# A change to a kernel

A Trainium2 kernel in Tile for eight cores. Each change is traced through the code before it is run; then its result is given, and at the end why.

## The inputs

From the reference program:

~~~python
D_MODEL = 2048
BATCH = 1
SEQ = 256
DEPTH = 1
PLE_DIM = 256
R_HEADS = 16
R_HEAD = 64
R_WIDTH = R_HEADS * R_HEAD
DECAY_LORA = 64
AAA_LORA = 64
GATE_LORA = 160
R_GN_EPS = 64e-5
RWKV_COLS = 3 * R_WIDTH + DECAY_LORA + AAA_LORA + GATE_LORA
M_HEADS = 8
M_QK = 64
M_V = 128
M_WIDTH = M_HEADS * M_V
CONV_K = 4
CHUNK = 128
M_NORM_EPS = 1e-6
MLSTM_COLS = 2 * M_HEADS * M_QK + 2 * M_WIDTH + 2 * M_HEADS
GATE_COLS = 2 * D_MODEL
IN_COLS = RWKV_COLS + MLSTM_COLS + GATE_COLS
N_GROUPS = 4
EXPERTS_PER_GROUP = 8
N_EXPERTS = N_GROUPS * EXPERTS_PER_GROUP
TOP_K = 2
D_EXPERT = 512
MOE_BLOCK = 128
LN_EPS = 1e-5
ALPHA = (2 * DEPTH) ** 0.25
BETA = (8 * DEPTH) ** -0.25
kernel_name = 'hybrid_rwkv7_mlstm_hmoe_block'
F32 = jnp.float32
~~~

The reference program's inputs, by name, type and shape, before any split over the cores:

~~~text
x: bfloat16 [1, 256, 2048]
p: bfloat16 [1, 1, 256, 256]
w_in: bfloat16 [1, 2048, 10544]
mu_shift: bfloat16 [1, 3360]
w0: bfloat16 [1, 1024]
w_w2: bfloat16 [1, 64, 1024]
a0: bfloat16 [1, 1024]
w_a2: bfloat16 [1, 64, 1024]
w_g2: bfloat16 [1, 160, 1024]
k_k: bfloat16 [1, 1024]
k_a: bfloat16 [1, 1024]
r_k: bfloat16 [1, 16, 64]
lnx_w: bfloat16 [1, 1024]
lnx_b: bfloat16 [1, 1024]
conv_w: bfloat16 [1, 4, 1024]
conv_b: bfloat16 [1, 1024]
i_bias: bfloat16 [1, 8]
f_bias: bfloat16 [1, 8]
mh_w: bfloat16 [1, 1024]
b_gate: bfloat16 [1, 4096]
w_br: bfloat16 [1, 1024, 2048]
w_bm: bfloat16 [1, 1024, 2048]
w_out: bfloat16 [1, 2048, 2048]
ln1_w: bfloat16 [1, 2048]
ln1_b: bfloat16 [1, 2048]
w_rg: bfloat16 [1, 2048, 4]
b_rg: bfloat16 [1, 4]
w_re: bfloat16 [1, 2048, 32]
b_re: bfloat16 [1, 32]
w_gate: bfloat16 [1, 32, 2048, 512]
w_up: bfloat16 [1, 32, 2048, 512]
w_down: bfloat16 [1, 32, 512, 2048]
w_pg: bfloat16 [1, 2048, 2048]
w_ple: bfloat16 [1, 256, 2048]
ln2_w: bfloat16 [1, 2048]
ln2_b: bfloat16 [1, 2048]
~~~

## The kernel

This version passes the check below. Parts that the changes do not touch are left out, as marked.

~~~python
import math
import contextlib
import concourse.bass as bass
import concourse.tile as tile
from concourse import mybir
F32 = mybir.dt.float32
BF = mybir.dt.bfloat16
U8 = mybir.dt.uint8
I32 = mybir.dt.int32
ACT = mybir.ActivationFunctionType
ALU = mybir.AluOpType
AX = ("core_a", "core_b", "hbm")
RG = [list(range(8))]
ALPHA = 2.0 ** 0.25
CDEC = 0.5 * math.exp(-0.5)
CAP = 64
NR = 17
def input_shard_spec():
    return {
        "w_w2": (None, None, AX), "w_a2": (None, None, AX), "w_g2": (None, None, AX),
        "w0": (None, AX), "a0": (None, AX), "k_k": (None, AX), "k_a": (None, AX),
        "lnx_w": (None, AX), "lnx_b": (None, AX), "r_k": (None, AX, None),
        "i_bias": (None, AX), "f_bias": (None, AX), "mh_w": (None, AX),
        "w_br": (None, None, AX), "w_bm": (None, None, AX), "w_out": (None, None, AX),
        "w_pg": (None, None, AX), "w_ple": (None, None, AX),
        "w_gate": (None, AX, None, None), "w_up": (None, AX, None, None),
        "w_down": (None, AX, None, None),
    }
def kernel(tc, ins, outs):
    nc = tc.nc
    V, S, G, PE, SY = nc.vector, nc.scalar, nc.gpsimd, nc.tensor, nc.sync
# ... lines 32 to 36 left out
    with es:
        P = es.enter_context(tc.sbuf_pool(name="pers", bufs=1))
        RW = es.enter_context(tc.sbuf_pool(name="ring", bufs=11))
        PS = es.enter_context(tc.psum_pool(name="ps", bufs=4))
        QS = es.enter_context(tc.psum_pool(name="qs", bufs=2))
        GS = es.enter_context(tc.psum_pool(name="gs", bufs=2))
        esA = contextlib.ExitStack()
        W = esA.enter_context(tc.sbuf_pool(name="stage1", bufs=1))
        W2 = esA.enter_context(tc.sbuf_pool(name="stage1r", bufs=2))
        _n = [0]
        def ps(shape, dt=F32, pool=None):
            _n[0] += 1
            if pool is not None:
                return pool.tile(shape, dt, tag="q", name=f"ps{_n[0]}")
            return PS.tile(shape, dt, tag="ps", name=f"ps{_n[0]}")
        def sb(shape, dt, name, pool=P, tag=None):
            if tag:
                return pool.tile(shape, dt, name=name, tag=tag)
            return pool.tile(shape, dt, name=name)
        moe_ring = [None, 0]
        def ring(n=4096):
            _n[0] += 1
            if moe_ring[0] is not None:
                c = moe_ring[1]
                moe_ring[1] += 1
                if c in (10, 11, 22, 23):
                    return moe_ring[0].tile([128, n], BF, tag="w2", name=f"rw{_n[0]}")
            return RW.tile([128, n], BF, tag="w", name=f"rw{_n[0]}")
        def tt(out, a, b, op, eng=V):
            return eng.tensor_tensor(out=out, in0=a, in1=b, op=op)
        def ts(out, a, s1, s2, o0, o1=None, eng=V):
            if o1 is None:
                return eng.tensor_scalar(out=out, in0=a, scalar1=s1, scalar2=None, op0=o0)
            return eng.tensor_scalar(out=out, in0=a, scalar1=s1, scalar2=s2, op0=o0, op1=o1)
        def stt(out, a, s, b, o0, o1):
            return V.scalar_tensor_tensor(out=out, in0=a, scalar=s, in1=b, op0=o0, op1=o1)
        def act(out, in_, func, bias=None, scale=None):
            kw = {}
            if bias is not None:
                kw["bias"] = bias
            if scale is not None:
                kw["scale"] = scale
            return S.activation(out=out, in_=in_, func=func, **kw)
        def mm(out, lhsT, rhs, start, stop):
            PE.matmul(out, lhsT, rhs, start=start, stop=stop)
        nhalf = sb([128, 4], F32, "nhalf")
        V.memset(nhalf[:], -0.5)
        def rsqrt(name, out, x, n, eps, op=ALU.add, pool=None):
            xe = sb([128, n], F32, name + "xe", pool or W)
            ts(xe[:], x, eps, None, op)
            return tt(out, xe[:], nhalf[:, 0:n], ALU.pow, G)
        w_in = ins["w_in"]
        warm = sb([128, 4], F32, "warm")
        act(warm[:], nhalf[:], ACT.Tanh)
        idn = sb([128, 128], BF, "idn")
        G.memset(idn[:], 1.0)
        G.affine_select(out=idn[:], in_=idn[:], pattern=[[-1, 128]], compare_op=ALU.is_equal, fill=0.0, base=0, channel_multiplier=1)
        io_t = sb([128, 256], I32, "io_t", W)
        io_s = sb([128, 128], I32, "io_s", W, tag="t_ios")
# ... lines 96 to 114 left out
        G.dma_start(out=prow2[4:5, :].rearrange("k (a c) -> k a c", a=2), in_=ins["conv_b"][:, :].rearrange("k (a b) -> k a b", a=2)[:, :, ds(pid_g * 64, 64)])
        G.dma_start(out=prow2[5:6, :], in_=ins["r_k"][0].rearrange("h k -> (h k)").unsqueeze(0))
        for q in range(2):
            G.dma_start(out=prow2[6 + 2 * q:8 + 2 * q, :], in_=ins["b_gate"][0, ds(pid_g * 256 + 2048 * q, 256)].rearrange("(j c) -> j c", j=2))
# ... lines 119 to 124 left out
        def rowb(name, src, n):
            t = sb([128, n], BF, name)
            G.dma_start(out=t[:], in_=src.partition_broadcast(128))
            return t
        mhw = rowb("mhw", ins["mh_w"][0, :], 128)
        lnxw = rowb("lnxw", ins["lnx_w"][0, :], 128)
        lnxb = rowb("lnxb", ins["lnx_b"][0, :], 128)
        def wcols(dst, col, n, q=4):
            for j in range(0, 16, q):
                SY.dma_start(out=dst[:, j:j + q, :], in_=w_in[0, j * 128:(j + q) * 128, ds(col, n)].rearrange("(j p) c -> p j c", p=128))
        LW = 288
        wgi = sb([128, 16, 65], BF, "wgi", W)
# ... lines 137 to 161 left out
        for q in range(2):
            r_ = ring()[:].rearrange("p (j c) -> p j c", c=256)
            wg.append(r_)
        for q in (1, 0):
            wcols(wg[q], pid * 256 + 6448 + 2048 * q, 256, 4)
# ... lines 167 to 184 left out
        for jg in range(4):
            for t in range(2):
# ... lines 187 to 189 left out
                (V.tensor_copy if t else S.copy)(out=xT[:, 4 * jg:4 * jg + 4, t * 128:(t + 1) * 128], in_=p[:])
        iot2 = sb([128, 256], F32, "iot")
        iot = iot2[:, 0:128]
        bits = sb([1, 4], F32, "bits")
        for e in range(4):
            V.memset(bits[:, e:e + 1], float(1 << e))
        ios = sb([128, 128], F32, "ios", W, tag="t_io2")
        V.tensor_copy(out=iot2[:], in_=io_t[:])
        V.tensor_copy(out=ios[:], in_=io_s[:])
        idf = sb([128, 128], F32, "idf")
# ... lines 200 to 219 left out
        msk = sb([128, 2, 128], U8, "msk", W)
        stt(msk[:, 0, :], xr[:], 1.0, ltm[:], ALU.is_equal, ALU.mult)
        ts(msk[:, 1, :], kx[:], 1.0, None, ALU.is_equal)
        stp = sb([128, 3, 128], BF, "stp", W)
        for q in range(3):
# ... lines 225 to 228 left out
        MT0 = sb([128, 2, 2, 128], BF, "MT0", W)
        V.tensor_copy(out=MM0[:].rearrange("p c h t -> p (c h) t"), in_=idn[:].unsqueeze(1).to_broadcast([128, 4, 128]))
        V.tensor_copy(out=MT0[:].rearrange("p c h t -> p (c h) t"), in_=idn[:].unsqueeze(1).to_broadcast([128, 4, 128]))
        ET = sb([128, 2, 3, 2, 128], BF, "ET", W)
        T3 = sb([128, 2, 3, 2, 128], BF, "T3", W)
        KR = sb([128, 2, 2, 2, 128], BF, "KR", W)
# ... lines 235 to 237 left out
        def busy(n, after):
            p = ps([128, 512], pool=QS)
            with tc.issue_after(after.ins):
                for _ in range(n):
                    mm(p[:], idn[:], wpl[:].rearrange("p a b -> p (a b)"), True, True)
        def proj(w, c0, n, pool=None, after=None):
            if after is not None:
                with tc.issue_after(after.ins):
                    return proj(w, c0, n, pool)
            p = ps([n, 256], pool=pool)
            for j in range(16):
                wj = w[j // 8][:, j % 8, c0:c0 + n] if isinstance(w, list) else w[:, j, c0:c0 + n]
                last_mm[0] = PE.matmul(p[:], wj, xT[:, j, :], start=j == 0, stop=j == 15)
            return p
        def shift(name, p, mu, om_, n, odt=F32):
            rot = name in ("wa", "g1", "g2")
            zp = sb([n, 257], F32, name + "zp", W2, tag="zp")
            V.memset(zp[:, 0:1], 0.0)
            act(zp[:, 1:257], p, ACT.Copy, scale=mu)
            z = sb([n, 256], odt, name + "z", W2 if rot else W, tag="zt" if rot else None)
            stt(z[:], p, om_, zp[:, 0:256], ALU.mult, ALU.add)
            return z
        def shifti(name, p, i, odt=F32):
            return shift(name, p[:], cols[:, i:i + 1], omu[:, i:i + 1], 128, odt)
        pkp = proj(wkk, 0, 128)
        pcol = ps([128, 9], BF, pool=QS)
# ... lines 264 to 286 left out
        rnt = sb([128, 4], F32, "rnt", W)
        pow_k = rsqrt("rk", rnt[:], pn[:], 4, 1e-24, ALU.max)
        with tc.issue_after(pow_k.ins):
            xc = sb([128, 2, 256], F32, "xc", tag="xc")
# ... lines 291 to 302 left out
        rnx = sb([128, 4, 64], F32, "rnx", W, tag="t_rnx")
        V.tensor_copy(out=rnx[:], in_=rnt[:].unsqueeze(2).to_broadcast([128, 4, 64]))
        Q = sb([128, 257], F32, "Q", W)
        V.memset(Q[:, 0:1], 0.0)
# ... lines 307 to 328 left out
        def c2(a):
            return a.rearrange("p (c t) -> p c t", c=2)
        LT = [sb([128, 2, 128], BF, f"LT{c}", W) for c in range(2)]
        for c in range(2):
# ... lines 333 to 342 left out
            act(LT[c][:], pls[:], ACT.Copy)
            V.copy_predicated(out=MM0[:, c], mask=msk[:, 0, :].unsqueeze(1).to_broadcast([128, 2, 128]), data=pl[:])
            tt(ET[:, c, 0], LT[c][:], stp[:, 0, :].unsqueeze(1).to_broadcast([128, 2, 128]), ALU.mult)
            V.copy_predicated(out=MT0[:, c], mask=msk[:, 1, :].unsqueeze(1).to_broadcast([128, 2, 128]), data=LT[c][:])
            for lv in (1, 2):
                tt(ET[:, c, lv], LT[c][:], stp[:, lv, :].unsqueeze(1).to_broadcast([128, 2, 128]), ALU.mult, G)
        MM = [MM0[:, c] for c in range(2)]
        MT = [MT0[:, c] for c in range(2)]
# ... lines 351 to 420 left out
        BK = sb([128, 2, 128], BF, "BK", W)
# ... lines 422 to 425 left out
        for c in range(2):
            sl = slice(c * 128, (c + 1) * 128)
            for q0, n, lhs, r in ((0, 1, Bn, KR[:, c, 1].rearrange("p b t -> p (b t)")), (1, 2, Kn, KR[:, c].rearrange("p a b t -> p (a b t)"))):
                p = ps([128, n, 2, 128], pool=QS)
                mm(p[:].rearrange("p a b t -> p (a b t)"), lhs[:, sl], r, True, True)
                if c == 0:
                    for a in range(n):
                        tt(T3[:, c, q0 + a], p[:, a], cmask[:, (q0 + a) % 2, :].unsqueeze(1).to_broadcast([128, 2, 128]), ALU.mult)
                else:
                    S.copy(out=T3[:, c, q0:q0 + n], in_=p[:])
# ... lines 436 to 446 left out
        bv = sb([128, 2, 2, 64], F32, "bv", W)
        tt(bv[:], vT[:].rearrange("p t (h c) -> p t h c", h=2), bon[:].unsqueeze(3).to_broadcast([128, 2, 2, 64]), ALU.mult, G)
        bvf = bv[:].rearrange("p t a b -> p t (a b)")
        tt(bvf, bvf, lnxb[:].unsqueeze(1).to_broadcast([128, 2, 128]), ALU.add, G)
        yps = []
        for c in range(2):
# ... lines 453 to 463 left out
            U = sb([128, 2, 64], BF, f"U{c}", W)
# ... lines 465 to 473 left out
            for h in range(2):
# ... lines 475 to 478 left out
                mm(yp[:, h, :], T3[:, c, 0, h, :], U[:, h, :], False, True)
            yps.append(yp)
        ifbf = sb([1, 2], F32, "ifbf", W)
        with tc.issue_after(last_v.ins):
# ... lines 483 to 525 left out
        act(mk_[:], ct[64:128, :], ACT.Copy, scale=0.0625)
        pg = ps([128, 2, 128], pool=QS)
        for t in range(2):
            mm(pg[:, t, :], sg1[:, t * 128:(t + 1) * 128], wgg[:, 0, :], True, False)
            mm(pg[:, t, :], sg2[:, t * 128:(t + 1) * 128], wgg[0:32, 1, :], False, True)
        lwg = sb([128, 2, 128], F32, "lwg", W)
        bvg = sb([128, 2, 128], F32, "bvg", W)
        tt(lwg[:], pg[:], lnxw[:].unsqueeze(1).to_broadcast([128, 2, 128]), ALU.mult)
        tt(bvg[:], pg[:], bvf, ALU.mult)
        yTr = [sb([128, 128], BF, f"yTr{t}") for t in range(2)]
        for t in range(2):
# ... lines 537 to 562 left out
        def bcast(i, every, mine, **kw):
            n = cc.remote_dma_broadcast_einops(every, mine, remote_sem=cc.sems[i], **kw)
            sent = nc.cur_bb.bb.instructions[-1]
            cc.wait_inc(cc.sems[i], n, acquire=[every])
            return sent
        for t in range(2):
            sent_y = bcast(1 + t, yra[t], yTr[t][:], repeat="R p t -> S p R t")
# ... lines 570 to 594 left out
        for s_, t0_, n in ((0, 0, 256), (1, 128, 128)):
            ex = sb([128, n], F32, f"ex{s_}", W, tag="t_av" if s_ == 0 else "t_io3")
            act(ex[:], pM[:, t0_:t0_ + n], ACT.Exp, bias=gcol[:, 0, s_:s_ + 1], scale=-1.0)
            G.affine_select(out=ex[:, 0:128], in_=ex[:, 0:128], pattern=[[1, 128]], compare_op=ALU.is_ge, fill=0.0, base=0, channel_multiplier=-1)
            exs.append(ex)
        ST = sb([128, 3, 128], BF, "ST", W)
        for s_, t0_, n, o in ((0, 0, 256, 0), (1, 128, 128, 2)):
# ... lines 602 to 639 left out
        W = es.enter_context(tc.sbuf_pool(name="stage2", bufs=1, reuse_waits="tile"))
# ... lines 641 to 689 left out
        wrb = sb([128, 16, NR], BF, "wrb", W)
        tt(wrb[:], wrs[:], l1[:, 1, :].unsqueeze(2).to_broadcast([128, 16, NR]), ALU.mult)
        tt(wrs[:], wrs[:], l1[:, 0, :].unsqueeze(2).to_broadcast([128, 16, NR]), ALU.mult)
        prc = ps([128, 2, NR], pool=QS)
        for q, w_ in ((0, wrb), (1, wrs)):
# ... lines 695 to 729 left out
        OH = sb([128, 2, 4, CAP], BF, "OH", W)
        OHw = sb([128, 2, 4, CAP], BF, "OHw", W)
        OHT = sb([128, 2, 256], BF, "OHT", W)
        own = sb([128, 2, 4], F32, "own", W)
# ... lines 734 to 739 left out
        t8 = sb([128, 2, 8], F32, "t8", W)
        rk = sb([128, 2, 4], F32, "rk", W)
        pple = [ps([128, 256], pool=GS) for _ in range(2)]
        def ple(t, a):
            for j in range(16):
                mm(pple[a][:, t * 128:(t + 1) * 128], wpg[:, j, a * 128:(a + 1) * 128], x1T[:, j, t * 128:(t + 1) * 128], j == 0, j == 15)
        prt = ps([128, 2, NR], pool=QS)
        prk = ps([128, 2, 4], pool=QS)
        for t in range(2):
# ... lines 749 to 751 left out
            pow_l = rsqrt(f"l1r{t}", l1r[:, t:t + 1], mv[:, t, 1:2], 1, 1e-5, pool=W)
            for q in range(4):
                p = ps([128, 4, 128], BF)
                for j in range(4):
                    PE.transpose(p[:, j, :], x1a[:, t, 2 * q + j // 2, (j % 2) * 64:(j % 2) * 64 + 64].bitcast(BF), idn[:])
                last_cp = (V.tensor_copy if q % 2 else S.copy)(out=x1T[:, 4 * q:4 * q + 4, t * 128:(t + 1) * 128], in_=p[:])
            for j in range(16):
                last_rt = PE.matmul(prt[:, t, :], x1T[:, j, t * 128:(t + 1) * 128], wrs[:, j, :], start=j == 0, stop=j == 15)
            with tc.issue_after(last_rt.ins):
                ple(0, t)
            with tc.issue_after(last_cp.ins):
                ts(xh[:, t, :].rearrange("p (a b) -> p a b", a=8), x1a[:, t, :, 0:128].bitcast(BF), mv[:, t, 0:1], l1r[:, t:t + 1], ALU.subtract, ALU.mult)
            stt(lg[:, t, :], rcc[:, 1, :], mv[:, t, 0:1], prt[:, t, :], ALU.mult, ALU.add)
            stt(lg[:, t, :], lg[:, t, :], l1r[:, t:t + 1], rcc[:, 0, :], ALU.mult, ALU.add)
            V.tensor_reduce(out=gm[:, t:t + 1], in_=lg[:, t, 0:4], axis=mybir.AxisListType.X, op=ALU.max)
            V.max(out=t8[:, t, :], in_=lg[:, t, 4:12])
            tt(gsel[:, t:t + 1], lg[:, t, 16:17], gm[:, t:t + 1], ALU.is_ge)
            last_mo = stt(mo[:, t, :], lg[:, t, 12:16], t8[:, t, 1:2], gsel[:, t:t + 1].to_broadcast([128, 4]), ALU.is_ge, ALU.mult)
            ts(rk[:, t], mo[:, t], -4096.0, 4096.0, ALU.mult, ALU.add)
        for t in range(2):
            with tc.issue_after(last_rt.ins):
                prk_mm = PE.matmul(prk[:, t, :], gtm[:], mo[:, t, :], start=True, stop=t == 0)
                if t:
                    prk_mm = PE.matmul(prk[:, 1, :], onb[:], mo[:, 0, :], start=False, stop=True)
        for t in range(2):
            with tc.issue_after(last_mo.ins):
                tt(rk[:, t], rk[:, t], prk[:, t], ALU.add)
                tt(OH[:, t], iot2[:, 0:CAP].unsqueeze(1).to_broadcast([128, 4, CAP]), rk[:, t].unsqueeze(2).to_broadcast([128, 4, CAP]), ALU.is_equal)
        with tc.issue_after(prk_mm.ins):
            ple(1, 0)
        lw1 = sb([128, 2, 2, 256], BF, "lw1", W)
        lw2 = sb([128, 2, 2, 256], BF, "lw2", W)
        with tc.issue_after(pow_l.ins):
            for dst, names in ((lw1, ("ln1_w", "ln1_b")), (lw2, ("ln2_w", "ln2_b"))):
                for q, nm in enumerate(names):
                    for g in range(4):
                        G.dma_start(out=dst[32 * g:32 * g + 32, q], in_=ins[nm][0, :].rearrange("(d g c) -> g d c", d=2, g=4)[g].partition_broadcast(32))
        XsT = sb([128, 16, 4 * CAP], BF, "XsT", tag="C")
        for j2 in range(8):
            p = ps([128, 2, 4 * CAP])
            for a in range(2):
                j = 2 * j2 + a
                for t in range(2):
                    last_g = PE.matmul(p[:, a, :], xh[:, t, j * 128:(j + 1) * 128], OH[:, t].rearrange("p a b -> p (a b)"), start=t == 0, stop=t == 1)
            for a in range(2):
                j = 2 * j2 + a
                if j2 % 2:
                    last_xs = ts(XsT[:, j, :], p[:, a, :], l1[:, 0, j:j + 1], l1[:, 1, j:j + 1], ALU.mult, ALU.add)
                else:
                    act(XsT[:, j, :], p[:, a, :], ACT.Identity, bias=l1[:, 1, j:j + 1], scale=l1[:, 0, j:j + 1])
        with tc.issue_after(last_g.ins):
            ple(1, 1)
        sgs = [sb([128, 256], F32, f"sg{a}", W, tag=f"sg{a}") for a in range(2)]
        for a in range(2):
            S.copy(out=sgs[a][:], in_=pple[a][:])
        late = contextlib.ExitStack()
        late.enter_context(tc.issue_after(last_xs.ins))
        pcn = ps([1, 4], pool=QS)
        for t in range(2):
            mm(pcn[:], onb[:, 0:1], mo[:, t, :], t == 0, t == 1)
        cnt = sb([1, 12], F32, "cnt", W)
        flg = sb([1, 1], I32, "flg", W)
        stt(cnt[:, 0:4], pcn[:], CAP + 0.5, bits[:], ALU.is_gt, ALU.mult)
        ts(cnt[:, 4:8], pcn[:], 128.5, 16.0, ALU.is_gt, ALU.mult)
        tt(cnt[:, 0:4], cnt[:, 0:4], cnt[:, 4:8], ALU.add)
        V.tensor_reduce(out=cnt[:, 8:9], in_=cnt[:, 0:4], axis=mybir.AxisListType.X, op=ALU.add)
        V.tensor_copy(out=flg[:], in_=cnt[:, 8:9])
        c4 = sb([128, 2, 8], F32, "c4", W)
        ge = sb([128, 2, 4], F32, "ge", W)
        tt(ge[:], lg[:, :, 0:4], gm[:].unsqueeze(2).to_broadcast([128, 2, 4]), ALU.subtract)
        act(ge[:], ge[:], ACT.Exp)
        el = sb([128, 2, 5], F32, "el", W)
        tt(el[:, :, 0:4], lg[:, :, 12:16], t8[:, :, 0:1].to_broadcast([128, 2, 4]), ALU.subtract)
        tt(el[:, :, 4:5], t8[:, :, 1:2], t8[:, :, 0:1], ALU.subtract)
        act(el[:], el[:], ACT.Exp)
        V.tensor_reduce(out=c4[:, :, 0:1], in_=ge[:], axis=mybir.AxisListType.X, op=ALU.add)
        stt(c4[:, :, 1:2], el[:, :, 4:5], 1.0, c4[:, :, 0:1], ALU.add, ALU.mult)
        ts(c4[:, :, 1:2], c4[:, :, 1:2], 2.0, None, ALU.mult)
        V.reciprocal(out=c4[:, :, 2:3], in_=c4[:, :, 1:2])
        tt(own[:], el[:, :, 0:4], c4[:, :, 2:3].to_broadcast([128, 2, 4]), ALU.mult)
        for t in range(2):
            tt(OHw[:, t], OH[:, t], own[:, t, :].unsqueeze(2).to_broadcast([128, 4, CAP]), ALU.mult)
        late.close()
        def onehots():
            for pr in range(2):
                p = ps([128, 2, 128], BF, pool=QS)
                for t in range(2):
                    PE.transpose(p[:, t, :], OHw[:, t, 2 * pr:2 * pr + 2, :].rearrange("p a b -> p (a b)"), idn[:])
                S.copy(out=OHT[:, pr, :], in_=p[:].rearrange("p a b -> p (a b)"))
        ET_ = mybir.EngineType
        CE = (ET_.PE, ET_.Activation, ET_.DVE)
        def onehot(dst, e, s0, n):
            for t in range(2):
                tt(dst[:, t, :], iot2[:, s0:s0 + n], rk[:, t, e:e + 1].to_broadcast([128, n]), ALU.is_equal)
        H2 = sb([128, 4, 4, 64], BF, "H2o", W)
        ho = sb([128, 2, 256], BF, "ho", W)
        OH2T = sb([128, 4, 256], BF, "OH2T", W)
        povf = sb([128, 2, 8, 256], BF, "povf", W)
        with tc.issue_after(sent_ym):
            G.memset(povf[:].rearrange("p a b c -> p (a b c)"), 0.0)
        def swish(h_, gate, up, w):
            th_ = sb([128, 512], F32, "tho", W, tag="xo")
            act(th_[:, 0:w], gate, ACT.Tanh, scale=0.5)
            stt(th_[:, 0:w], th_[:, 0:w], 1.0, gate, ALU.add, ALU.mult)
            tt(h_, th_[:, 0:w], up, ALU.mult)
        def flip(dst, h_, n):
            p = ps([128, 4, n], BF, pool=QS)
            for f in range(4):
                PE.transpose(p[:, f, :], h_[:, f * 128:(f + 1) * 128], idn[0:n, 0:n])
            S.copy(out=dst, in_=p[:])
        def weighted(oh, e, dst, n):
            for t in range(2):
                tt(oh[:, t, :], oh[:, t, :], own[:, t, e:e + 1].to_broadcast([128, n]), ALU.mult)
            p = ps([128, 256], pool=GS)
            for r0 in range(0, 128, n):
                for t in range(2):
                    mm(p[r0:r0 + n, t * 128:(t + 1) * 128], oh[:, t, :], idn[:], True, True)
            V.tensor_copy(out=dst, in_=p[:])
        def over(e, wts):
            xo = sb([128, 16, 64], BF, f"xo{e}", W, tag="xo")
            for h in range(2):
                p = ps([128, 8, 64], pool=QS)
                for jj in range(8):
                    j = 8 * h + jj
                    for t in range(2):
                        mm(p[:, jj, :], xh[:, t, j * 128:(j + 1) * 128], oh4[:, t, e, :], t == 0, t == 1)
                if h:
                    for jj in range(8):
                        j = 8 + jj
                        act(xo[:, j, :], p[:, jj, :], ACT.Identity, bias=l1[:, 1, j:j + 1], scale=l1[:, 0, j:j + 1])
                else:
                    tt(xo[:, 0:8, :], p[:], l1[:, 0, 0:8].unsqueeze(2).to_broadcast([128, 8, 64]), ALU.mult)
                    tt(xo[:, 0:8, :], xo[:, 0:8, :], l1[:, 1, 0:8].unsqueeze(2).to_broadcast([128, 8, 64]), ALU.add)
            pg = [ps([128, 256], pool=GS) for _ in range(2)]
            for q in range(2):
                for j in range(16):
                    for h in range(2):
                        mm(pg[q][64 * h:64 * h + 64, :], xo[:, j, :], wts[q][j // 8][:, j % 8, 256 * h:256 * h + 256], j == 0, j == 15)
            swish(ho[:, e % 2, :], pg[0][:], pg[1][:], 256)
        def over_down(e, dh, wd):
            if dh == 0:
                p = ps([128, 2, 2, 64], BF, pool=QS)
                for b in range(2):
                    PE.transpose(p[:, b].rearrange("p a s -> p (a s)"), ho[:, e % 2, b * 128:(b + 1) * 128], idn[:])
                S.copy(out=H2[:, e].rearrange("p (a b) s -> p a b s", a=2), in_=p[:].rearrange("p b a s -> p a b s"))
            y2 = sb([128, 512], BF, f"y2{e}{dh}", W, tag=f"y2{dh}")
            py = ps([128, 512], pool=QS)
            for f in range(4):
                for n in range(2):
                    mm(py[64 * n:64 * n + 64, :], H2[:, e, f, :], wd[:, f, n * 512:(n + 1) * 512], f == 0, f == 3)
            V.tensor_copy(out=y2[:, 0:256], in_=py[:, 0:256])
            S.copy(out=y2[:, 256:512], in_=py[:, 256:512])
            for i2 in (0, 2, 1, 3):
                hs = slice(64 * (i2 // 2), 64 * (i2 // 2) + 64)
                p = ps([128, 2, 256], pool=GS if i2 % 2 else QS)
                o = povf[:, dh, 2 * i2:2 * i2 + 2, :]
                for a in range(2):
                    i = 2 * (i2 % 2) + a
                    if i2 % 2:
                        mm(p[:, a, :], idn[:], o[:, a, :], True, False)
                    mm(p[:, a, :], y2[hs, i * 128:(i + 1) * 128], OH2T[hs, e, :], i2 % 2 == 0, True)
                if i2 % 2:
                    S.copy(out=o, in_=p[:])
                else:
                    tt(o, p[:], o, ALU.add)
        flag = nc.values_load(flg[0:1, 0:1], engines=CE, min_val=0, max_val=79)
        most = nc.values_load(flg[0:1, 0:1], engines=CE + (ET_.Pool,), min_val=0, max_val=79)
        pall = sb([128, 2, 8, 8, 32], BF, "pall", tag="A")
        fin = sb([128, 8, 2, 256], BF, "fin", tag="B")
        plea = sb([128, 8, 2, 32], BF, "plea")
        blk2 = contextlib.ExitStack()
        cc = blk2.enter_context(tc.collective(replica_groups=RG, sems=5, shared_outs=[pall[:], fin[:], plea[:]]))
        H = [sb([128, 4, CAP], BF, f"H{e}", W) for e in range(4)]
        oh4 = sb([128, 2, 4, 64], BF, "oh4", W)
        def over_onehots():
            ohw4 = sb([128, 2, 4, 64], BF, "ohw4", W, tag="own2")
            for t in range(2):
                with tc.issue_after(last_xs.ins):
                    tt(oh4[:, t], iot2[:, 64:128].unsqueeze(1).to_broadcast([128, 4, 64]), rk[:, t].unsqueeze(2).to_broadcast([128, 4, 64]), ALU.is_equal)
                tt(ohw4[:, t], oh4[:, t], own[:, t, :].unsqueeze(2).to_broadcast([128, 4, 64]), ALU.mult)
            for e in range(4):
                p = ps([128, 256], pool=GS)
                for r0 in (0, 64):
                    for t in range(2):
                        with tc.issue_after(last_gu[0].ins):
                            mm(p[r0:r0 + 64, t * 128:(t + 1) * 128], ohw4[:, t, e, :], idn[:], True, True)
                S.copy(out=OH2T[:, e, :], in_=p[:])
        def load_gu(e, nm):
            res = []
            for h in range(2):
                r_ = ring()[:].rearrange("p (j c) -> p j c", c=512)
                for j in range(8):
                    SY.dma_start(out=r_[:, j, :], in_=ins[nm][0, e, (8 * h + j) * 128:(8 * h + j + 1) * 128, :])
                res.append(r_)
            return res
        def swiglu(dst, pg, name, n):
            th_ = sb([128, 4, n], F32, name, W, tag=name)
            act(th_[:], pg[:, 0], ACT.Tanh, scale=0.5)
            stt(th_[:], th_[:], 1.0, pg[:, 0], ALU.add, ALU.mult)
            tt(dst, th_[:], pg[:, 1], ALU.mult)
        last_gu = [None]
        def gate_up(e):
            wts = [load_gu(e, "w_gate"), load_gu(e, "w_up")]
            def run(dst, x, name):
                pg = ps([128, 2, 4, CAP])
                for q in range(2):
                    for f in range(4):
                        for j in range(16):
                            last_gu[0] = PE.matmul(pg[:, q, f, :], wts[q][j // 8][:, j % 8, f * 128:(f + 1) * 128], x(j), start=j == 0, stop=j == 15)
                swiglu(dst, pg, name, CAP)
            run(H[e][:], lambda j: XsT[:, j, e * CAP:(e + 1) * CAP], "sth")
            if e == 0:
                with tc.issue_after(last_gu[0].ins):
                    onehots()
                over_onehots()
            with tc.issue_after(last_gu[0].ins), tc.If((flag & (1 << e)) > 0):
                over(e, wts)
        Y = sb([128, 2, 2048], BF, "Y", W, tag="x1T")
        def load_down(e, dh):
            r_ = ring()[:].rearrange("p (f c) -> p f c", c=1024)
            for n in range(2):
                for f in range(4):
                    SY.dma_start(out=r_[:, f, n * 512:(n + 1) * 512], in_=ins["w_down"][0, e, f * 128:(f + 1) * 128, dh * 1024 + n * 512:dh * 1024 + (n + 1) * 512])
            return r_
        def loads(pr, dh):
            return [load_down(2 * pr + i, dh) for i in range(2)]
        def down(pr, dh, wd):
            for n in range(2):
                py = ps([128, 512])
                for f in range(4):
                    for i in range(2):
                        mm(py[64 * i:64 * i + 64, :], H[2 * pr + i][:, f, :], wd[i][:, f, n * 512:(n + 1) * 512], f == 0, f == 3)
                (V.tensor_copy if n else S.copy)(out=Y[:, pr, dh * 1024 + n * 512:dh * 1024 + (n + 1) * 512], in_=py[:])
        def down_over(pr, dhs, wds):
            with tc.If((flag & (3 << 2 * pr)) > 0):
                for i in range(2):
                    with tc.If((flag & (1 << 2 * pr + i)) > 0):
                        for dh in dhs:
                            over_down(2 * pr + i, dh, wds[dh][i])
        def rest():
            n = 128
            xo = [sb([128, 8, n], BF, f"xo3{h}", W, tag=f"u{h + 1}") for h in range(2)]
            w3 = sb([128, 4, 512], BF, "w3", tag="gt")[:]
            for e in range(4):
                oh = sb([128, 2, n], BF, f"oh3{e}", W, tag="mixT0")
                onehot(oh, e, 128, n)
                for j0 in range(0, 16, 4):
                    p = ps([128, 4, n], pool=QS)
                    for jj in range(4):
                        j = j0 + jj
                        for t in range(2):
                            mm(p[:, jj, :], xh[:, t, j * 128:(j + 1) * 128], oh[:, t, :], t == 0, t == 1)
                    for jj in range(4):
                        j = j0 + jj
                        act(xo[j // 8][:, j % 8, :], p[:, jj, :], ACT.Identity, bias=l1[:, 1, j:j + 1], scale=l1[:, 0, j:j + 1])
                pg = [ps([128, 512], pool=QS) for _ in range(2)]
                for q, nm in enumerate(("w_gate", "w_up")):
                    for j0 in range(0, 16, 4):
                        G.dma_start(out=w3, in_=ins[nm][0, e, j0 * 128:(j0 + 4) * 128, :].rearrange("(j p) c -> p j c", p=128))
                        for j in range(4):
                            mm(pg[q][:], xo[(j0 + j) // 8][:, (j0 + j) % 8, :], w3[:, j, :], j0 + j == 0, j0 + j == 15)
                h_ = sb([128, 512], BF, f"h3{e}", W, tag="y20")
                swish(h_[:], pg[0][:], pg[1][:], 512)
                H3 = sb([128, 4, n], BF, f"H3{e}", W, tag="y21")
                flip(H3[:], h_, n)
                OH3T = sb([128, 256], BF, f"OH3T{e}", W, tag="mixT1")
                weighted(oh, e, OH3T[:], n)
                for dh in range(2):
                    for q in range(2):
                        G.dma_start(out=w3, in_=ins["w_down"][0, e, :, dh * 1024 + q * 512:dh * 1024 + (q + 1) * 512].rearrange("(f p) c -> p f c", p=128))
                        py = ps([128, 512], pool=QS)
                        for f in range(4):
                            mm(py[:], H3[:, f, :], w3[:, f, :], f == 0, f == 3)
                        y3 = sb([128, 512], BF, f"y3{e}{dh}{q}", W, tag="oh3y")
                        S.copy(out=y3[:], in_=py[:])
                        for i2 in range(2):
                            p = ps([128, 2, 256], pool=QS)
                            for a in range(2):
                                i = 2 * i2 + a
                                mm(p[:, a, :], y3[:, i * 128:(i + 1) * 128], OH3T[:], True, True)
                            o = povf[:, dh, 4 * q + 2 * i2:4 * q + 2 * i2 + 2, :]
                            tt(o, p[:], o, ALU.add)
        gate_up(0)
        gate_up(1)
        plem = sb([128, 8, 2, 32], BF, "plem", W)
        mrx = sb([128, 2, 2, 128], F32, "mrx", W, tag="u1")
        mrb = sb([128, 2, 256], F32, "mrb", W, tag="u2")
        p = ps([128, 2, 256], pool=QS)
        for t in range(2):
            with tc.issue_after(last_xs.ins):
                V.tensor_copy(out=mrx[:, 0, t, :], in_=mv[:, t, 0:1].to_broadcast([128, 128]))
                V.tensor_copy(out=mrx[:, 1, t, :], in_=l1r[:, t:t + 1].to_broadcast([128, 128]))
        for q in range(2):
            for t in range(2):
                mm(p[:, q, t * 128:(t + 1) * 128], mrx[:, q, t, :], idf[:], True, True)
        S.copy(out=mrb[:], in_=p[:])
        for a in range(2):
            sg = sgs[a]
            stt(sg[:], mrb[:, 0, :], pgb[:, a, 0:1], sg[:], ALU.mult, ALU.add)
            tt(sg[:], sg[:], mrb[:, 1, :], ALU.mult)
            act(sg[:], sg[:], ACT.Tanh, bias=pgb[:, a, 1:2], scale=0.5)
            stt(plem[:, :, a, :], sg[:].rearrange("p (s t) -> p s t", s=8), 1.0, pls2[:, a].rearrange("p (s t) -> p s t", s=8), ALU.add, ALU.mult)
        bcast(0, plea[:], plem[:], rearrange="R p S a t -> S p R a t")
        own2 = sb([128, 2, 256], BF, "own2", W, tag="own2")
        with tc.issue_after(last_xs.ins):
            V.memset(own2[:], 0.0)
        for t in range(2):
            V.tensor_copy(out=own2[:, t, t * 128:(t + 1) * 128], in_=idn[:])
        sel = sb([128, 2, 32], BF, "sel", W)
        V.tensor_copy(out=sel[:], in_=own2[:, :, ds(pid_v * 32, 32)])
        base = sb([128, 512], F32, "base", tag="xc")
        p = ps([128, 512], pool=QS)
        for dh in range(2):
            for g in range(4):
                c = (dh * 4 + g) * 256
                for t in range(2):
                    mm(p[32 * g:32 * g + 32, dh * 256:dh * 256 + 256], sel[:, t, :], xh[:, t, c:c + 256], t == 0, t == 1)
        stt(base[:], p[:], ALPHA, lw1[:, 0].rearrange("p a b -> p (a b)"), ALU.mult, ALU.mult)
        stt(base[:], lw1[:, 1].rearrange("p a b -> p (a b)"), ALPHA, base[:], ALU.mult, ALU.add)
        wd = [loads(0, dh) for dh in range(2)]
        for dh in range(2):
            down(0, dh, wd[dh])
        down_over(0, (0, 1), wd)
        gate_up(2)
        gate_up(3)
        with tc.If(most > 15):
            rest()
        part = sb([128, 2, 8, 8, 32], BF, "part", W, tag="xh")
        pT = [ps([128, 256], pool=QS) for _ in range(2)]
        acc = sb([128, 512], F32, "acc", W)
        st2 = sb([128, 2, 6], F32, "st2", W)
        wd = [loads(1, dh) for dh in range(2)]
        for dh in range(2):
            down(1, dh, wd[dh])
            down_over(1, (dh,), wd)
            for i2 in range(4):
                pc_ = ps([128, 2, 256])
                for a in range(2):
                    i = 8 * dh + 2 * i2 + a
                    mm(pc_[:, a, :], idn[:], povf[:, dh, 2 * i2 + a, :], True, False)
                    for pr in range(2):
                        last_c = PE.matmul(pc_[:, a, :], Y[:, pr, i * 128:(i + 1) * 128], OHT[:, pr, :], start=False, stop=pr == 1)
                o = part[:, dh, :, 2 * i2:2 * i2 + 2, :]
                (V.tensor_copy if i2 % 2 else S.copy)(out=o, in_=pc_[:].rearrange("p a (s t) -> p s a t", s=8))
            bcast(1 + dh, pall[:, dh], part[:, dh], rearrange="R p S a t -> S p R a t")
        for dh in range(2):
            for a in range(2):
                for r in range(9):
                    with tc.issue_after(last_c.ins):
                        for g in range(4):
                            i = 2 * g + a
                            if r == 0:
                                src = plea[:, 4 * dh + g, a, :]
                            else:
                                src = pall[:, dh, r - 1, i, :]
                            mm(pT[dh][32 * g:32 * g + 32, a * 128:a * 128 + 128], src, idn[:], r == 0, r == 8)
            sl = slice(dh * 256, dh * 256 + 256)
            tt(acc[:, sl], pT[dh][:], base[:, sl], ALU.add)
            V.bn_stats(out=st2[:, dh, :], in_=acc[:, sl])
        mg = sb([128, 4], F32, "mg", W)
        V.bn_aggr(out=mg[:, 0:2], in_=st2[:].rearrange("p a b -> p (a b)"))
        stt(mg[:, 1:2], mg[:, 0:1], mg[:, 0:1], mg[:, 1:2], ALU.mult, ALU.add)
        grp = sb([128, 4, 32], F32, "grp")
        for g in range(4):
            for q in range(4):
                V.tensor_scalar(out=grp[32 * g:32 * g + 32, q, :], in0=idf[32 * g:32 * g + 32, 32 * g:32 * g + 32], scalar1=0.25, scalar2=None, op0=ALU.mult)
        p = ps([128, 2], pool=QS)
        mm(p[:], grp[:].rearrange("p a b -> p (a b)"), mg[:, 0:2], True, True)
        ms = sb([128, 4], F32, "ms", W)
        V.tensor_copy(out=ms[:, 0:2], in_=p[:])
        stt(ms[:, 2:3], ms[:, 0:1], ms[:, 0:1], ms[:, 1:2], ALU.mult, ALU.subtract)
        ts(ms[:, 2:3], ms[:, 2:3], -1.0, 0.0, ALU.mult, ALU.max)
        rsqrt("l2r", ms[:, 3:4], ms[:, 2:3], 1, 1e-5, pool=W)
        o1 = sb([128, 512], BF, "o1", W, tag="sg0")
        o2 = sb([128, 2, 256], BF, "o2", W, tag="sg1")
        for dh in range(2):
            sl = slice(dh * 256, dh * 256 + 256)
            stt(o1[:, sl], acc[:, sl], ms[:, 0:1], lw2[:, 0, dh, :], ALU.subtract, ALU.mult)
        for dh in range(2):
            sl = slice(dh * 256, dh * 256 + 256)
            stt(o2[:, dh, :], o1[:, sl], ms[:, 3:4], lw2[:, 1, dh, :], ALU.mult, ALU.add)
            bcast(3 + dh, fin[:, :, dh, :], o2[:, dh, :], repeat="R p f -> S p R f")
            for g in range(4):
                SY.dma_start(out=outs[0][0, :, dh * 1024 + g * 256:dh * 1024 + (g + 1) * 256].rearrange("(r t) c -> t r c", r=8), in_=fin[32 * g:32 * g + 32, :, dh, :])
        blk2.close()
        if len(outs) > 1:
            dbg = outs[1]
            SY.dma_start(out=dbg[0:128, 0:128], in_=yTr[0][:])
            SY.dma_start(out=dbg[0:128, 128:256], in_=yTr[1][:])
            SY.dma_start(out=dbg[0:128, 256:512], in_=yTm[:])
            for t in range(2):
                for j in range(2):
                    SY.dma_start(out=dbg[128:256, j * 256 + t * 128:j * 256 + t * 128 + 128], in_=mixT[t][:, j, :])
            SY.dma_start(out=dbg[256:384, 0:4096], in_=x1T[:].rearrange("p a t -> p (a t)"))
            SY.dma_start(out=dbg[384:512, 0:4096], in_=pall[:].rearrange("p a b c d -> p (a b c d)"))
~~~

## The check

Each version is built for the chip and then run in the instruction-level simulator with its race detector on. The run must end, and the outputs must be finite and agree with the reference within bounds. A version can fail by a data race, a semaphore race, a deadlock, NaN or inf, wrong values, a read of memory that it has not written, or a refusal by the build. The simulator fills memory that was never written with NaN and refuses most reads of bytes that still belong to an earlier tile. Tile gives a tile its slot at its first write; tiles of one tag take their slots in the order in which the code first writes them, while other ready work may be reordered; a deadlock over slots is found when the kernel is built.

## Change 1, to the kernel above

~~~diff
--- before.py
+++ after.py
@@ -914,8 +914,6 @@
                     S.copy(out=o, in_=p[:])
                 else:
                     tt(o, p[:], o, ALU.add)
-        flag = nc.values_load(flg[0:1, 0:1], engines=CE, min_val=0, max_val=79)
-        most = nc.values_load(flg[0:1, 0:1], engines=CE + (ET_.Pool,), min_val=0, max_val=79)
         pall = sb([128, 2, 8, 8, 32], BF, "pall", tag="A")
         fin = sb([128, 8, 2, 256], BF, "fin", tag="B")
         plea = sb([128, 8, 2, 32], BF, "plea")
@@ -923,11 +921,12 @@
         cc = blk2.enter_context(tc.collective(replica_groups=RG, sems=5, shared_outs=[pall[:], fin[:], plea[:]]))
         H = [sb([128, 4, CAP], BF, f"H{e}", W) for e in range(4)]
         oh4 = sb([128, 2, 4, 64], BF, "oh4", W)
+        for t in range(2):
+            with tc.issue_after(last_xs.ins):
+                tt(oh4[:, t], iot2[:, 64:128].unsqueeze(1).to_broadcast([128, 4, 64]), rk[:, t].unsqueeze(2).to_broadcast([128, 4, 64]), ALU.is_equal)
         def over_onehots():
             ohw4 = sb([128, 2, 4, 64], BF, "ohw4", W, tag="own2")
             for t in range(2):
-                with tc.issue_after(last_xs.ins):
-                    tt(oh4[:, t], iot2[:, 64:128].unsqueeze(1).to_broadcast([128, 4, 64]), rk[:, t].unsqueeze(2).to_broadcast([128, 4, 64]), ALU.is_equal)
                 tt(ohw4[:, t], oh4[:, t], own[:, t, :].unsqueeze(2).to_broadcast([128, 4, 64]), ALU.mult)
             for e in range(4):
                 p = ps([128, 256], pool=GS)
@@ -948,24 +947,29 @@
             th_ = sb([128, 4, n], F32, name, W, tag=name)
             act(th_[:], pg[:, 0], ACT.Tanh, scale=0.5)
             stt(th_[:], th_[:], 1.0, pg[:, 0], ALU.add, ALU.mult)
-            tt(dst, th_[:], pg[:, 1], ALU.mult)
+            return tt(dst, th_[:], pg[:, 1], ALU.mult)
         last_gu = [None]
+        last_sw = [last_xs]
+        regs = []
         def gate_up(e):
             wts = [load_gu(e, "w_gate"), load_gu(e, "w_up")]
             def run(dst, x, name):
                 pg = ps([128, 2, 4, CAP])
-                for q in range(2):
-                    for f in range(4):
-                        for j in range(16):
-                            last_gu[0] = PE.matmul(pg[:, q, f, :], wts[q][j // 8][:, j % 8, f * 128:(f + 1) * 128], x(j), start=j == 0, stop=j == 15)
-                swiglu(dst, pg, name, CAP)
+                with tc.issue_after(last_sw[0].ins):
+                    for q in range(2):
+                        for f in range(4):
+                            for j in range(16):
+                                last_gu[0] = PE.matmul(pg[:, q, f, :], wts[q][j // 8][:, j % 8, f * 128:(f + 1) * 128], x(j), start=j == 0, stop=j == 15)
+                last_sw[0] = swiglu(dst, pg, name, CAP)
             run(H[e][:], lambda j: XsT[:, j, e * CAP:(e + 1) * CAP], "sth")
             if e == 0:
                 with tc.issue_after(last_gu[0].ins):
-                    onehots()
-                over_onehots()
-            with tc.issue_after(last_gu[0].ins), tc.If((flag & (1 << e)) > 0):
+                    regs.append(nc.values_load(flg[0:1, 0:1], engines=CE, min_val=0, max_val=79))
+            with tc.issue_after(last_sw[0].ins), tc.If((regs[0] & (1 << e)) > 0):
                 over(e, wts)
+            if e == 0:
+                with tc.issue_after(last_gu[0].ins):
+                    regs.append(nc.values_load(flg[0:1, 0:1], engines=CE + (ET_.Pool,), min_val=0, max_val=79))
         Y = sb([128, 2, 2048], BF, "Y", W, tag="x1T")
         def load_down(e, dh):
             r_ = ring()[:].rearrange("p (f c) -> p f c", c=1024)
@@ -983,9 +987,9 @@
                         mm(py[64 * i:64 * i + 64, :], H[2 * pr + i][:, f, :], wd[i][:, f, n * 512:(n + 1) * 512], f == 0, f == 3)
                 (V.tensor_copy if n else S.copy)(out=Y[:, pr, dh * 1024 + n * 512:dh * 1024 + (n + 1) * 512], in_=py[:])
         def down_over(pr, dhs, wds):
-            with tc.If((flag & (3 << 2 * pr)) > 0):
+            with tc.If((regs[0] & (3 << 2 * pr)) > 0):
                 for i in range(2):
-                    with tc.If((flag & (1 << 2 * pr + i)) > 0):
+                    with tc.If((regs[0] & (1 << 2 * pr + i)) > 0):
                         for dh in dhs:
                             over_down(2 * pr + i, dh, wds[dh][i])
         def rest():
@@ -1033,6 +1037,9 @@
                             tt(o, p[:], o, ALU.add)
         gate_up(0)
         gate_up(1)
+        with tc.issue_after(last_sw[0].ins):
+            onehots()
+            over_onehots()
         plem = sb([128, 8, 2, 32], BF, "plem", W)
         mrx = sb([128, 2, 2, 128], F32, "mrx", W, tag="u1")
         mrb = sb([128, 2, 256], F32, "mrb", W, tag="u2")
@@ -1073,9 +1080,9 @@
             down(0, dh, wd[dh])
         down_over(0, (0, 1), wd)
         gate_up(2)
+        with tc.If(regs[1] > 15):
+            rest()
         gate_up(3)
-        with tc.If(most > 15):
-            rest()
         part = sb([128, 2, 8, 8, 32], BF, "part", W, tag="xh")
         pT = [ps([128, 256], pool=QS) for _ in range(2)]
         acc = sb([128, 512], F32, "acc", W)
~~~

### Trace

**Step 1, the diff in order.**
- Hunk 1 removes the two `nc.values_load` calls into `flag` and `most`.
- Hunk 2 lifts the two `oh4` compares out of `over_onehots` to the top level (DVE, reading `iot2` and `rk`).
- Hunk 3 makes `swiglu` return its last `tt`, and adds `last_sw` and `regs`. It wraps the expert matmuls in `issue_after(last_sw)`, loads `regs[0]` after expert 0's SwiGLU, gates `over` with `last_sw`, and loads `regs[1]` after expert 0's If.
- Hunk 4 renames `flag` to `regs[0]` in `down_over`.
- Hunk 5 puts `onehots()` and `over_onehots()` after `gate_up(1)`. Tiles: QS, GS, tag `own2`, `OHT`, `OH2T`.
- Hunk 6 moves `rest()` before `gate_up(3)`. Tags: `u1`, `u2`, `gt`, `mixT0`, `mixT1`, `y20`, `y21`, `xo`, `oh3y`; it also touches `povf`.

**Step 2, names and registers.** Is any read made before its entry exists?
- `regs` starts empty. In `gate_up(0)` the first append precedes `tc.If((regs[0] & (1 << e)) > 0)`, and the second append follows that If.
- `gate_up(1)`, `(2)` and `(3)` add nothing. `down_over` reads `regs[0]` and the `rest` gate reads `regs[1]`, both traced after `gate_up(0)`.
- No printed line still says `flag` or `most`.
- Engines: `over` and `over_down` issue on PE, ACT and DVE only, which is `CE`. `rest` adds `G.dma_start`, and `regs[1]` is loaded on `CE + (ET_.Pool,)`.

So each branch has its register on every engine that its body uses.

**Step 3, the flag value.** Are the bytes of `flg` written before the late loads? `V.tensor_copy(out=flg[:], in_=cnt[:, 8:9])` is traced in the `late` block, long before. The reads sit later in the trace, so Tile orders them behind that write. The largest value is 1+2+4+8 plus 4·16 = 79, which matches `max_val=79`. `flg` has no tag shared in any printed line, so holding it longer evicts nobody visible. The loads now fall inside the `tc.collective` block. That block already held the Ifs that computed on these registers; how it treats a register load is not shown.

**Step 4, `issue_after` on the matmuls.** `last_sw` begins as `last_xs`. At `j2 = 7`, 7 % 2 = 1, so the last value is a `ts` on DVE. `issue_after` adds edges only from instructions on that instruction's own engine. The block holds only PE matmuls, so no edge results. Could data then be unordered? The matmuls read `XsT` and ring tiles and write `pg`, all tracked tile accesses. For e = 0, 1, 3 they wait for their own DMAs and for the slices of `XsT`. The wrapper is inert, not harmful.

**Step 5, the If after SwiGLU.** `last_sw[0] = swiglu(...)` is the DVE `tt(dst, th_[:], pg[:, 1], ALU.mult)`; `tt` returns the instruction, so `.ins` exists, as with `pow_k.ins`. The If's DVE work follows it, and that multiply waits for all 128 matmuls of `pg`. Can this close a cycle? The multiply needs `pg` and `th_`, neither produced by the If. Next trip, e = 1: the PE matmuls write a fresh `pg` from PS, of 2·4·64·4 = 2048 bytes, one bank of four, and `over` takes no PS slot. No cycle at e = 0, 1 or 3.

**Step 6, `over` before `over_onehots`.** For e = 0, `over` reads `oh4[:, t, e, :]`. Previously `over_onehots` filled it just ahead of that If. Is it still written first? The compares for t = 0 and 1 are now at top level, before any `gate_up`, so `oh4` is complete. `over` does not read `OH2T`. Its reader is `over_down`, first traced in `down_over(0, ...)`, after `over_onehots()` has written `OH2T[:, e, :]` for e = 0..3. `OHT` is read only in the final `pc_` loop. Both orders close.

**Step 7, slots of the moved onehots.**
- GS has two slots. First-write order is now: the two `pple`, freed by the `sgs` copies; two `pg` in `over(0)`; two in `over(1)`; then four `p` in `over_onehots`, each freed by `S.copy(out=OH2T...)`. At most two are live together.
- QS: `onehots` uses two, each freed by its ACT copy, then `mrb`'s `p`, then `base`'s.
- Tag `own2`: `ohw4` first, `own2` second. `V.memset(own2[:], 0.0)` waits for the eight-per-tile-pair reads of `ohw4`. Those PE reads wait for `last_gu` of expert 1, which does not need `own2`.

Order in code and need agree.

**Step 8, correction to Step 7.** "Eight-per-tile-pair" is wrong: the matmuls are 4 experts × 2 halves × 2 t = 16 in total. The conclusion stands.

**Step 9, the moved `rest()`.** Does it destroy anything that `gate_up(3)` or later work reads?
- Its `xo30` and `xo31` take `u1` and `u2` after `mrx` and `mrb`, whose readers (the `idf` matmuls and the `stt`/`tt` on `sgs`) are all traced earlier.
- `h_` and `H3` take `y20` and `y21`, after `over_down` of pair 0 and before that of pair 1. Both are in trace order.
- Tag `xo`: `over(2)`'s `xo2` and `tho`, then `rest`'s `tho` four times, then `over(3)`'s `xo3`. Each predecessor is read before the next first write. `over(3)`'s name `xo3` differs from `xo30`.
- `ho`: `over(2)` wrote `ho[:, 0]` and `rest` does not touch it. `over(3)` writes `ho[:, 1]`; `over_down(2, ...)` reads slot 0 later.
- `xh` is read by `rest` and by `over(3)`, both before `part` takes its tag.
- `povf` gets additive updates. `rest` now comes before `over(3)`, but `over_down` of pair 1 still follows, so the sum is the same.

**Step 10, PSUM in `rest`.** The `xo` tiles go through QS one at a time. Then two `pg` fill both QS slots until `swish` reads them, and only then does `flip` ask for one. `pT` takes both QS slots after `gate_up(3)`, in code order behind `over(3)`. `down_over(1)` also asks for QS, but `pT`'s first write is in the later loop, and slots go by first write. This part is unchanged by the diff.

**Step 11, ring order.** Ring calls remain e0: 4, e1: 4, pair 0: 4, e2: 4, e3: 4, pair 1: 4. `rest` loads into `gt`, not the ring. `gate_up(3)`'s loads are on SP, which is not in the `rest` If. How `moe_ring` is set is left out; the call order is the same.

**Step 12, operands.** The moved compares, copies and transposes are the same instructions with the same shapes. GpSimd meets no PSUM operand; the Trainium skill says it cannot touch PSUM, and `rest` gives it DMAs into SBUF only.

**Step 13, weighing.** No fault has been found. The riskiest new access is the early `over(e, wts)` read of `oh4`, closed by the top-level `tt(oh4[:, t], ...)`. The late `OH2T` is closed by `over_onehots()` standing before `down_over(0, (0, 1), wd)`. What remains is a build deadlock or a quirk of the register load inside the collective, which no printed line supports. The forecast is a pass.

Verdict before the run: it passes the check (chance of passing: 80 in 100).

### Result

The version passed the check.

## Why change 1 passed

A near version read memory that it had not written, or went out of bounds:

~~~text
concourse.bass_interp.WorkerFailure: Worker process crashed during simulation: 5 (exit code 1)
Worker 5 raised RuntimeError: Attempt to read data for sbuf tensor oh4_1728 (id: 242) accessed memory that's potentially conflicting with
- bvg_910 (line 55, id: 149)
~~~

From that version to this one:

~~~diff
--- before.py
+++ after.py
@@ -922,9 +922,10 @@
         H = [sb([128, 4, CAP], BF, f"H{e}", W) for e in range(4)]
         oh4 = sb([128, 2, 4, 64], BF, "oh4", W)
+        for t in range(2):
+            with tc.issue_after(last_xs.ins):
+                tt(oh4[:, t], iot2[:, 64:128].unsqueeze(1).to_broadcast([128, 4, 64]), rk[:, t].unsqueeze(2).to_broadcast([128, 4, 64]), ALU.is_equal)
         def over_onehots():
             ohw4 = sb([128, 2, 4, 64], BF, "ohw4", W, tag="own2")
             for t in range(2):
-                with tc.issue_after(last_xs.ins):
-                    tt(oh4[:, t], iot2[:, 64:128].unsqueeze(1).to_broadcast([128, 4, 64]), rk[:, t].unsqueeze(2).to_broadcast([128, 4, 64]), ALU.is_equal)
                 tt(ohw4[:, t], oh4[:, t], own[:, t, :].unsqueeze(2).to_broadcast([128, 4, 64]), ALU.mult)
             for e in range(4):
~~~

The place that could most easily have broken is `over(e, wts)` inside `gate_up`. It reads `oh4[:, t, e, :]` in its If, and `gate_up(0)` and `gate_up(1)` now trace that If before `over_onehots()`, which stands after `gate_up(1)`. What keeps it right is the top-level loop `tt(oh4[:, t], iot2[:, 64:128]...` for t = 0 and 1, traced ahead of `gate_up(0)`.

In the near version those compares were still in `over_onehots`. `oh4` therefore had no write before `over` read it. The rule, from the check's text, is that Tile gives a tile its slot at its first write and the simulator refuses most reads of bytes still belonging to an earlier tile. The message fits: reading `oh4_1728` met `bvg_910`, a first-stage tile. The message does not name the reading instruction; it is likely a matmul of `over` for expert 0 or 1 on worker 5, since the other reader, the `ohw4` multiply, follows the write.

`OH2T` also moved late, but its only reader, `over_down`, is first traced in `down_over(0, (0, 1), wd)`, after `over_onehots()`. In the original kernel, `over_onehots()` ran inside `gate_up(0)` before the If, which protected the read.

The trace in hindsight. The forecast was right. Step 6 decided it: it asked whether `oh4` is written before the If and closed that with the top-level compares, the same lines by which the near version differs. Step 7's "eight-per-tile-pair" is false; the count is 4 experts × 2 halves × 2 values of t = 16, as step 8 corrected. The other counts hold on recounting: 2·4·64·4 = 2048 bytes, 128 matmuls per `pg`, four ring calls per expert and per pair. Step 11 rested in part on left-out lines about `moe_ring`, and step 3 left open a register load inside the collective block. The pass settles both doubts for the build and simulator, not for the chip.

To carry over. When a helper that fills a tile is moved past a conditional block, list every reader of each tile it fills and check that the first write of each stays ahead of its first reader in the code, conditional readers included.
